# A change to a kernel

A Trainium2 kernel in Tile. Each change is traced through the code before it is run; then its result is given, and at the end why.

## The inputs

From the reference program:

~~~python
D_MODEL = 1024
BATCH = 1
SEQ = 1024
DEPTH = 1
GRID_W = 64
D_MIX = 2 * D_MODEL
SSM_HEADS = 16
SSM_HEAD_DIM = 64
D_SSM = SSM_HEADS * SSM_HEAD_DIM
SSM_GROUPS = 2
HEADS_PER_GROUP = SSM_HEADS // SSM_GROUPS
D_STATE = 128
D_CONV = 5
CHUNK = 128
CONV_DIM = D_SSM + 2 * SSM_GROUPS * D_STATE
NA_HEADS = 16
NA_HEAD_DIM = 64
D_NA = NA_HEADS * NA_HEAD_DIM
NA_MAX_ROWS = 8
NA_COLS = 16
D_FF = 4 * D_MODEL
PROJ_DIM = D_SSM + CONV_DIM + 2 * SSM_HEADS + 3 * D_NA
EPS = 1e-5
kernel_name = "hymba_ssd_natten_sqrelu_block"
_drawn_inputs = setup_inputs
def setup_inputs(seed: int = 0) -> dict:
    key = jax.random.key(seed)
    ks = jax.random.split(key, 20)
    f32 = jnp.float32
    L = DEPTH
    nrm = lambda k, shape, s: jax.random.normal(k, shape, f32) * s
    dt0 = jnp.exp(jax.random.uniform(ks[4], (L, 2, SSM_HEADS), f32, np.log(1e-3), np.log(1e-1)))
    dt_bias = dt0 + jnp.log(-jnp.expm1(-dt0))
    a_log = jnp.log(jax.random.uniform(ks[5], (L, 2, SSM_HEADS), f32, 1.0, 16.0))
    return {
        "x": jax.random.normal(ks[0], (BATCH, SEQ, D_MODEL), f32),
        "norm_mix_w": 1.0 + nrm(ks[1], (L, D_MODEL), 0.02),
        "w_in": nrm(ks[2], (L, D_MODEL, PROJ_DIM), D_MODEL ** -0.5),
        "conv_w": nrm(ks[3], (L, D_CONV, CONV_DIM), D_CONV ** -0.5),
        "conv_b": nrm(ks[6], (L, CONV_DIM), 0.02),
        "dt_bias_fwd": dt_bias[:, 0],
        "dt_bias_bwd": dt_bias[:, 1],
        "a_log_fwd": a_log[:, 0],
        "a_log_bwd": a_log[:, 1],
        "d_skip": 1.0 + nrm(ks[7], (L, SSM_HEADS), 0.02),
        "ssm_norm_w": 1.0 + nrm(ks[8], (L, D_SSM), 0.02),
        "q_norm_w": 1.0 + nrm(ks[9], (L, NA_HEAD_DIM), 0.02),
        "k_norm_w": 1.0 + nrm(ks[10], (L, NA_HEAD_DIM), 0.02),
        "rel_pos_bias": nrm(ks[11], (L, NA_HEADS, 2 * NA_MAX_ROWS - 1, 2 * NA_COLS - 1), 0.1),
        "w_out": nrm(ks[12], (L, D_MIX, D_MODEL), D_MIX ** -0.5),
        "norm_mlp_w": 1.0 + nrm(ks[13], (L, D_MODEL), 0.02),
        "w_mlp_in": nrm(ks[14], (L, D_MODEL, D_FF), D_MODEL ** -0.5),
        "w_mlp_out": nrm(ks[15], (L, D_FF, D_MODEL), D_FF ** -0.5),
    }
def setup_inputs(seed=0):
    import zlib
    import numpy as np
    out = dict(_drawn_inputs(seed))
    spreads = {}
    factors = {'norm_mix_w': 2.885,
     'conv_b': 2.881,
     'd_skip': 8.0,
     'ssm_norm_w': 5.012,
     'q_norm_w': 8.0,
     'k_norm_w': 8.0,
     'rel_pos_bias': 6.867,
     'norm_mlp_w': 3.349}
    for name, (base, spread) in spreads.items():
        noise = np.random.default_rng([zlib.crc32(name.encode()), seed]).standard_normal(out[name].shape)
        drawn = base * np.exp(spread * noise) if base else spread * noise
        out[name] = __import__('jax').numpy.asarray(drawn.astype(out[name].dtype))
    for name, factor in factors.items():
        out[name] = (out[name] * factor).astype(out[name].dtype)
    return out
~~~

## The kernel

This version passes the check below. Parts that the changes do not touch are left out, as marked.

~~~python
from contextlib import ExitStack, contextmanager
from functools import partial
import numpy as np
import concourse.bass as bass
import concourse.tile as tile
from concourse import mybir
from concourse._compat import with_exitstack
F32 = mybir.dt.float32
F32R = mybir.dt.float32r
BF16 = mybir.dt.bfloat16
I32 = mybir.dt.int32
AF = mybir.ActivationFunctionType
ALU = mybir.AluOpType
PSUM = bass.MemoryType.PSUM
DRAM = bass.MemoryType.DRAM
P = 128
T = 1024
D = 1024
NT = T // P
KD = D // P
PROJ = 5664
OFF_Z, OFF_X, OFF_DT, OFF_Q, OFF_K, OFF_V = 0, 1024, 2560, 2592, 3616, 4640
DFF = 4096
EPS = 1e-5
NEG = -1.0e30
HD = 64
# ... lines 27 to 73 left out
):
    nc = tc.nc
    mul, add, sub = ALU.mult, ALU.add, ALU.subtract
    cp = ctx.enter_context(tc.tile_pool(name="cp", bufs=1))
    wp = ctx.enter_context(tc.tile_pool(name="wp", bufs=1))
    ps = ctx.enter_context(tc.tile_pool(name="ps", bufs=1, space=PSUM))
    dr = ctx.enter_context(tc.tile_pool(name="dr", bufs=1, space=DRAM))
    phase = {}
    def enter_phase(ph, i, mm, extra):
        phase["ps"] = ph.enter_context(
            tc.tile_pool(name=f"ps{i}", bufs=1, space=PSUM, reuse_waits="tile")
# ... lines 85 to 91 left out
        if extra:
            wx = ph.enter_context(tc.tile_pool(name=f"wx{i}", bufs=1, reuse_waits="tile"))
            phase["w"] += [wx] * extra
            phase["r"] += [wx] * 2
    def ps_mm(name="mm"):
        return phase["ps"].tile([P, 512], F32, tag="mm", name=name, bufs=phase["mm"])
    def ps_tp(name="tp"):
        return ps.tile([P, 512], F32, tag="tp", name=name, bufs=2)
    def ps_s(name="s"):
        return ps.tile([P, 512], F32, tag="s", name=name, bufs=2)
    def ps_v(name="v"):
        return phase["ps"].tile([P, 512], F32, tag="v", name=name, bufs=phase["v"])
    q_dr = dr.tile([2, 2, 4, P, T], F32, name="q_dr")
    k_dr = dr.tile([2, 2, 4, P, T], F32, name="k_dr")
    v_dr = dr.tile([NT, P, 16, 2, HD], F32, name="v_dr")
    sz_dr = dr.tile([NT, P, D], F32, name="sz_dr")
    xs_dr = dr.tile([NT, P, D], F32, name="xs_dr")
    steps = [(c, g) for g in range(2) for c in range(NT)]
    seg_dr = {s: dr.tile([P, 2, 512], F32, name=f"seg_dr{s[0]}{s[1]}") for s in steps}
    sb_dr = {s: dr.tile([P, 512], F32, name=f"sb_dr{s[0]}{s[1]}") for s in steps}
    y_dr = dr.tile([NT, P, D], F32, name="y_dr")
    na_dr = dr.tile([NT, P, D], F32, name="na_dr")
    rd_dr = dr.tile([8, 16, P], F32, name="rd_dr")
    cum_dr = dr.tile([2, P, P], F32, name="cum_dr")
    t2_dr = dr.tile([16, 16, 8, 384], F32, name="t2_dr")
    t1_dr = dr.tile([16, 8, 31, 24], F32, name="t1_dr")
    ident = cp.tile([P, P], F32, name="ident")
    half = cp.tile([P, 8], F32, name="half")
    nc.gpsimd.memset(half, -0.5)
    def load_raw(view, n=1024):
        rpool = phase["r"][phase["m"] % len(phase["r"])]
        phase["m"] += 1
        raw = rpool.tile(
            [P, 1024], F32, tag="wraw", name="wraw", bufs=phase["r"].count(rpool)
        )
        dst = raw[:, 0:n]
        if len(view.shape) == 3:
            dst = dst.rearrange("p (a f) -> p a f", a=view.shape[1])
        nc.sync.dma_start(dst, view)
        return raw
    def split_raw(raw, lo_eng, n=1024):
        pool = phase["w"][phase["n"] % len(phase["w"])]
        phase["n"] += 1
        hi, lo = (
            pool.tile([P, 1024], F32R, tag=t, name=t, bufs=phase["w"].count(pool))
            for t in ("wh", "wl")
        )
        split_to((hi[:, 0:n], lo[:, 0:n]), raw[:, 0:n], lo_eng)
        return hi, lo
    def load_w(view, lo_eng, n=1024):
        return split_raw(load_raw(view, n), lo_eng, n)
    def load_w_nat(src, r0, nk, c0, lo_eng):
        tiles = []
        for k2 in range(nk // 2):
            v = src[r0 + 256 * k2 : r0 + 256 * (k2 + 1), c0 : c0 + 512]
            tiles.append(load_w(v.rearrange("(a p) f -> p a f", p=P), lo_eng))
        def get(k):
            hi, lo = tiles[k // 2]
            s = slice((k % 2) * 512, (k % 2) * 512 + 512)
            return hi[:, s], lo[:, s]
        return get
    def load_w_col(src, c0, n, lo_eng):
        v = src[:, c0 : c0 + n]
        hi, lo = load_w(v.rearrange("(k p) f -> p k f", p=P), lo_eng, KD * n)
        def get(k):
            s = slice(k * n, (k + 1) * n)
            return hi[:, s], lo[:, s]
        return get
    def mm3(pt, ah, al, bh, bl, first, last):
        nc.tensor.matmul(pt, lhsT=ah, rhs=bh, start=first, stop=False)
        nc.tensor.matmul(pt, lhsT=ah, rhs=bl, start=False, stop=False)
        return nc.tensor.matmul(pt, lhsT=al, rhs=bh, start=False, stop=last)
    def split_to(hl, src, eng):
        nc.scalar.activation(hl[0], src, AF.Copy)
        eng.tensor_tensor(hl[1], src, hl[0].bitcast(F32), op=sub)
    def split_from_psum(hi, lo, src, scalar=None):
        if scalar is None:
            top = nc.scalar.activation(hi, src, AF.Copy)
            nc.vector.tensor_tensor(lo, src, hi.bitcast(F32), op=sub)
        else:
            top = nc.scalar.activation(hi, src, AF.Copy, scale=scalar)
            nc.vector.scalar_tensor_tensor(
                lo, src, scalar, hi.bitcast(F32), op0=mul, op1=sub
            )
        return top
    def to_grid(dst, h):
        v = dst.rearrange("p (i b j) -> p b i j", b=8, j=8)
        return v[:, 4 * h : 4 * h + 4]
    def from_blocks(src):
        return src.rearrange("p (b i j) -> p b i j", b=4, j=8)
    def inv_rms(pool, ss, n, width, tag):
        r = pool.tile([P, width], F32, tag=tag, name=tag, bufs=2)
        nc.gpsimd.tensor_scalar(r, ss, 1.0 / n, EPS, op0=mul, op1=add)
        nc.gpsimd.tensor_tensor(r, r, half[:, 0:width], op=ALU.pow)
        return r
    with ExitStack() as ph:
        enter_phase(ph, 1, 3, 1)
        hp = ph.enter_context(tc.tile_pool(name="hp", bufs=1))
        hTh = hp.tile([P, KD, T], F32R, name="hTh")
        hTl = hp.tile([P, KD, T], F32R, name="hTl")
        sp = ph.enter_context(tc.tile_pool(name="sp", bufs=1, side="right"))
        bT = sp.tile([P, 2, T], F32, name="bT")
        cT = sp.tile([P, 2, T], F32, name="cT")
        bNh = sp.tile([P, NT, 2, P], F32R, name="bNh")
        bNl = sp.tile([P, NT, 2, P], F32R, name="bNl")
        acum = sp.tile([P, 2, NT, 16], F32, name="acum")
        c1 = sp.tile([P, 2, NT, 16], F32, name="c1")
        e1 = sp.tile([P, 2, NT, 16], F32, name="e1")
        ed = sp.tile([P, 2, NT, 16], F32, name="ed")
        wd = sp.tile([P, 2, NT, 16], F32, name="wd")
        dt = sp.tile([P, 2, NT, 16], F32, name="dt")
        rcol = cp.tile([P, NT], F32, name="rcol")
        p1 = ExitStack()
        rp = p1.enter_context(tc.tile_pool(name="rp", bufs=1, side="right", reuse_waits="tile"))
        rrow = rp.tile([P, T], F32, name="rrow")
        with ExitStack() as p0:
            xp = p0.enter_context(tc.tile_pool(name="xp", bufs=8, side="right", reuse_waits="tile"))
            ssq = rp.tile([P, NT], F32, name="ssq")
            nrow = xp.tile([KD, P], F32, name="nrow", bufs=1)
            ncol = rp.tile([P, KD], F32, name="ncol")
            xb = x[0].rearrange("(i b j) d -> i b j d", b=8, j=8)
            xts = [xp.tile([P, D], F32, tag="xt", name="xt") for _ in range(NT)]
            early = {}
            def early_w(*fts):
                for ft in fts:
                    early[ft] = load_w_col(w_in[0], OFF_X + ft * P, P, nc.gpsimd)
            nc.sync.dma_start(ident, cst_d[:, 0:P])
            nc.sync.dma_start(nrow, norm_mix_w[0].rearrange("(k p) -> k p", p=P))
            for h in range(2):
# ... lines 221 to 227 left out
                if h == 0:
                    cst = sp.tile([P, 3, P], F32, name="cst")
# ... lines 230 to 235 left out
                for k in range(KD):
                    pt = (ps_tp, ps_s)[k % 2]("ptn")
                    for j, t in enumerate(ts):
                        nc.tensor.transpose(
                            pt[:, j * P : (j + 1) * P], xts[t][:, k * P : (k + 1) * P], ident
# ... lines 241 to 251 left out
                dg = rp.tile([P, 4, P], F32, tag="zs", name="dg", bufs=2)
# ... lines 253 to 261 left out
        prow = sp.tile([82, P], F32, name="prow", bufs=1)
# ... lines 263 to 270 left out
        pcol = cp.tile([P, 82], F32, name="pcol")
# ... lines 272 to 275 left out
        lmask = sp.tile([P, P], I32, name="lmask")
        nc.sync.dma_start(lmask, lmask_d)
        dsk = sp.tile([P, 16], F32, name="dsk")
        nc.sync.dma_start(dsk, d_skip.partition_broadcast(P)[:, 0, :])
        def proj_col(get, m, h, pt):
            for k in range(KD):
                wh, wl = get(k)
                s = (slice(None), k, slice(h * 512, (h + 1) * 512))
                mm3(pt[0:m, :], wh, wl, hTh[s], hTl[s], k == 0, k == KD - 1)
        def hb(v):
            return v.unsqueeze(2).broadcast_to([P, 8, HD])
        def h8(v):
            return v.rearrange("p (e d) -> p e d", d=HD)
        with ExitStack() as px:
            qp = px.enter_context(tc.tile_pool(name="qp", bufs=2, side="right", reuse_waits="tile"))
            def decays():
                wraw = qp.tile([P, KD, 32], F32, tag="smxr", name="wraw", bufs=1)
# ... lines 293 to 295 left out
                wdt = qp.tile([P, KD, 2, 32], F32R, tag="xn", name="wdt")
# ... lines 297 to 300 left out
                dtT = qp.tile([P, T], F32, tag="acc", name="dtT")
                for h in range(2):
                    pt = ps_mm("pdt")
                    s = slice(h * 512, (h + 1) * 512)
                    for k in range(KD):
                        for i, ht in enumerate((hTh, hTl)):
                            nc.tensor.matmul(
                                pt[0:64],
# ... lines 309 to 324 left out
                bias = qp.tile([P, 2, 16], F32, name="bias", bufs=1)
                nega = qp.tile([P, 2, 16], F32, name="nega", bufs=1)
# ... lines 327 to 331 left out
                def tmp(name):
                    return qp.tile(sm, F32, tag="sm" + name, name=name, bufs=1)
                def bc(a):
                    return a.unsqueeze(2).broadcast_to(sm)
# ... lines 336 to 380 left out
                cum = qp.tile([P, 256], F32, name="cum", bufs=1)
# ... lines 382 to 384 left out
            def xbc(fts):
                todo = []
                for ft in fts:
                    eng = nc.gpsimd if ft > 7 else nc.vector
                    get = early.get(ft) or load_w_col(w_in[0], OFF_X + ft * P, P, eng)
                    ub = qp.tile([P, T + 4], F32, tag="ub", name="ub", bufs=4)
# ... lines 391 to 405 left out
            def conv(ft, ub):
                def tap(k):
                    return pcol[:, k * 12 + ft : k * 12 + ft + 1]
                acc = qp.tile([P, T], F32, tag="acc", name="acc")
# ... lines 410 to 416 left out
                for k in range(1, 5):
                    nc.vector.scalar_tensor_tensor(
                        acc, ub[:, k : k + T], tap(k), acc, op0=mul, op1=add
                    )
                dst = acc if ft < 8 else (bT, cT)[(ft - 8) // 2][:, ft % 2, :]
                nc.scalar.activation(dst, acc, AF.Silu)
                if ft >= 10:
                    return
                xn = qp.tile([P, NT, P], F32, tag="xn", name="xn") if ft < 8 else None
                for g in range(2):
# ... lines 427 to 435 left out
                    if ft < 8:
                        nc.scalar.copy(xn[:, 4 * g : 4 * g + 4, :], pv)
                    else:
                        s = (slice(None), slice(4 * g, 4 * g + 4), ft - 8)
                        split_from_psum(bNh[s], bNl[s], pv)
# ... lines 441 to 449 left out
        zp = p1.enter_context(tc.tile_pool(name="zp", bufs=2, side="right", reuse_waits="tile"))
# ... lines 451 to 454 left out
        def in_order():
# ... lines 456 to 459 left out
            for ins in traced[start:]:
                if ins.engine in behind:
                    tc.add_manual_dep(
# ... lines 463 to 470 left out
        def t512(tag, bufs, dt=F32, n=512):
            return pool["p"].tile([P, n], dt, tag=tag, name=tag, bufs=bufs)
        cols = [OFF_Z, OFF_Z + 512]
        cols += [off + 512 * g for g in range(2) for off in (OFF_Q, OFF_K, OFF_V)]
        raws, tiles = {}, {}
        def raw_loads(j):
            raws[j] = [
                load_raw(
                    w_in[0][256 * k : 256 * (k + 1), cols[j] : cols[j] + 512].rearrange(
                        "(a p) f -> p a f", p=P
                    )
                )
                for k in range(4)
            ]
            tiles[j] = []
        def w_splits(j, n):
            for _ in range(n):
                tiles[j].append(split_raw(raws[j].pop(0), nc.vector))
        late = []
        out_pt = {}
        def piece(k):
            j, b = divmod(k, 8)
            pt = out_pt[k] = ps_mm("pz" if j < 2 else "pq")
            for i in range(KD):
                if i == 4:
                    while late:
                        late.pop(0)()
                hi, lo = tiles[j][i // 2]
                w = slice((i % 2) * 512, (i % 2) * 512 + 512)
                s = (slice(None), i, slice(b * P, (b + 1) * P))
                mm3(pt, hTh[s], hTl[s], hi[:, w], lo[:, w], i == 0, i == KD - 1)
        szb = sz_dr.rearrange("c p f -> (c p) f").rearrange("(i b j) f -> i b j f", b=8, j=8)
        turning, stores = {}, []
        def kind(k):
            return "z" if k < 16 else "qkv"[(k // 8 - 2) % 3]
        def leave(k):
            if not 0 <= k < 64:
                return
            j, b = divmod(k, 8)
            g = j if j < 2 else (j - 2) // 3
            pt, rt = out_pt.pop(k), rcol[:, b : b + 1]
            if j < 2:
                zs = rp.tile([P, 512], F32, tag="zs", name="zs", bufs=2)
                nc.scalar.activation(zs, pt, AF.Silu, scale=rt)
                stores.append(partial(nc.scalar.dma_start, szb[:, b, :, g * 512 : g * 512 + 512], zs))
            elif kind(k) == "v":
                hl = hp.tile([P, 8, 2, HD], F32R, tag="hl", name="hl", bufs=2)
                split_from_psum(hl[:, :, 0], hl[:, :, 1], h8(pt), rt)
                stores.append(
                    partial(nc.scalar.dma_start, v_dr[b, :, 8 * g : 8 * g + 8], hl.bitcast(F32))
                )
            else:
                qn = hp.tile([P, 512], F32, tag="qn", name="qn", bufs=2)
                nc.scalar.activation(qn, pt, AF.Square, scale=rt)
                ss = hp.tile([P, 8], F32, tag="sq", name="sq", bufs=2)
                nc.vector.tensor_reduce(ss, h8(qn), axis=mybir.AxisListType.X, op=add)
                turning[k] = [qn, inv_rms(hp, ss, HD, 8, "rq"), pt, rt]
        def scale(k):
            if k in turning:
                qn, r, pt, rt = turning[k]
                nc.vector.scalar_tensor_tensor(h8(qn), h8(pt), rt, hb(r), op0=mul, op1=mul)
                def turn():
                    tp = ps_tp("ptq")
                    for i in range(4):
                        s = slice(i * P, (i + 1) * P)
                        nc.tensor.transpose(tp[:, s], qn[:, s], ident)
                    turning[k].append(tp)
                late.append(turn)
        def split_turned(k):
            if k in turning:
                tp = turning.pop(k)[-1]
                j, b = divmod(k, 8)
                to, w = (q_dr, 80) if kind(k) == "q" else (k_dr, 81)
                hl = hp.tile([P, 2, 512], F32R, tag="hl", name="hl", bufs=2)
                split_from_psum(hl[:, 0], hl[:, 1], tp, pcol[:, w : w + 1])
# ... lines 546 to 552 left out
                    )
                )
        seg_at = {k: n for n, k in enumerate((1, 2, 4, 5, 7, 8, 10, 11, 13, 14))}
        seg_at.update({18 + (3 * n) // 2: n + 10 for n in range(22)})
        rbs = {}
        def seg_of(n):
            return n // 16, n // 2 % NT, n % 2
        def seg_load(n):
            g, c, q = seg_of(n)
            rb = pool["p"].tile([P, 2, 4, P], F32, tag="rb", name="rb", bufs=pool["rb"])
            r0 = c * 16 + 8 * g + 4 * q
            nc.sync.dma_start(
                rb.rearrange("p d h s -> p d (h s)"),
                cum_dr[:, r0 : r0 + 4, :].rearrange("d h s -> d (h s)").partition_broadcast(P),
            )
            rbs[n] = rb
        def seg_subtract(n):
            g, c, q = seg_of(n)
            h0 = 8 * g + 4 * q
            rb = rbs[n]
            seg = pool["p"].tile([P, 4, P], F32, tag="seg", name="seg", bufs=pool["seg"])
            for d, to in enumerate((seg, rb[:, 1])):
                nc.gpsimd.tensor_tensor(
                    to,
                    rb[:, d],
                    c1[:, d, c, h0 : h0 + 4].unsqueeze(2).broadcast_to([P, 4, P]),
                    op=sub,
                )
            rbs[n] = rb, seg
        def seg_select(n):
            g, c, q = seg_of(n)
            rb, seg = rbs.pop(n)
            nc.vector.copy_predicated(
                seg, lmask.unsqueeze(1).broadcast_to([P, 4, P]), rb[:, 1]
            )
            stores.append(
                partial(nc.scalar.dma_start, seg_dr[c, g][:, q], seg.rearrange("p h s -> p (h s)"))
            )
        back = [(NT - 1 - n % 7, n // 7) for n in range(14)]
        bxs, bhl, bpS, blast = {}, {}, {}, {}
        def weigh(d, c, g, xs, bufs):
            xw = t512("xw", bufs)
            hs = slice(8 * g, 8 * g + 8)
            nc.gpsimd.tensor_tensor(h8(xw), h8(xs), hb(wd[:, d, c, hs]), op=mul)
            return xw
        def x_split(xw, bufs):
            hl = [t512(f"x{i}", bufs, F32R) for i in "hl"]
            split_to(hl, xw, nc.vector)
            return hl
        def back_product(m):
            c, g = back[m]
            bpS[m] = ps_s("pS")
            mm3(bpS[m], bNh[:, c, g, :], bNl[:, c, g, :], *bhl.pop(m), True, True)
        def back_decay(m):
            c, g = back[m]
            new = t512("bst", 2)
            if g in blast:
                dec = ed[:, 1, c, 8 * g : 8 * g + 8]
                nc.gpsimd.tensor_tensor(h8(new), h8(blast[g]), hb(dec), op=mul)
            return new
        def back_add(m, new):
            c, g = back[m]
            if g in blast:
                nc.vector.tensor_tensor(new, new, bpS.pop(m), op=add)
            else:
                nc.vector.tensor_copy(new, bpS.pop(m))
            blast[g] = new
            stores.append(partial(nc.scalar.dma_start, sb_dr[c - 1, g], new))
        begin = {20 + (5 * n) // 2: n for n in range(16)}
        X = {n: {} for n in range(16)}
        st, ahead = {}, {}
        def at(k, off):
            n = begin.get(k - off)
            return [] if n is None else [(n, *steps[n], X[n])]
        def loads(n, c, g, v):
            v["xs"] = t512("xs", 2)
            nc.sync.dma_start(v["xs"], xs_dr[c, :, g * 512 : (g + 1) * 512])
            v["gm"] = []
            for q in range(2):
                gm = pool["p"].tile([P, 4, P], F32, tag=f"gm{q}", name="gm", bufs=2)
                nc.sync.dma_start(gm.rearrange("p h s -> p (h s)"), seg_dr[c, g][:, q])
                v["gm"].append(gm)
            if c < NT - 1:
                v["sb"] = t512("sb", 1)
                nc.sync.dma_start(v["sb"], sb_dr[c, g])
        def exps(n, c, g, v):
            for gm in v["gm"]:
                nc.scalar.activation(gm, gm, AF.Exp)
            v["c"] = [t512(f"c{i}", 2, F32R, P) for i in "hl"]
            split_to(v["c"], cT[:, g, c * P : (c + 1) * P], nc.vector)
            if c < NT - 1:
                v["b"] = [t512(f"b{i}", 1, F32R) for i in "hl"]
                split_to(v["b"], v["sb"], nc.vector)
                v["x"] = x_split(v["xw"], 1)
        def products(n, c, g, v):
            cs = slice(c * P, (c + 1) * P)
            v["pcb"] = ps_tp("pcb")
            nc.tensor.matmul(
                v["pcb"][:, 0:P], lhsT=bT[:, g, cs], rhs=cT[:, g, cs], start=True, stop=True
            )
            if c < NT - 1:
                v["pS"] = ps_s("pS")
                mm3(v["pS"], bNh[:, c, g, :], bNl[:, c, g, :], *v["x"], True, True)
                v["pyb"] = ps_s("py")
                mm3(v["pyb"], *v["c"], *v["b"], True, True)
        def forward_product(n, c, g, v):
            if c > 0:
                v["pyf"] = ps_s("py")
                mm3(v["pyf"], *v["c"], *ahead[g], True, True)
        def state_decay(n, c, g, v):
            if 0 < c < NT - 1:
                dec = ed[:, 0, c, 8 * g : 8 * g + 8]
                nc.gpsimd.tensor_tensor(h8(st[g]), h8(st[g]), hb(dec), op=mul)
        def state_add(n, c, g, v):
            if c == NT - 1:
                return
            if c == 0:
                st[g] = t512("st", 1)
                nc.vector.tensor_copy(st[g], v["pS"])
            else:
                nc.vector.tensor_tensor(st[g], st[g], v["pS"], op=add)
        def state_split(n, c, g, v):
            if c < NT - 1:
                ahead[g] = [t512(f"s{i}", 1, F32R) for i in "hl"]
                split_to(ahead[g], st[g], nc.vector)
        def carried(d, c, g, py):
            yo = t512("yo", 2)
            e = e1[:, d, c, 8 * g : 8 * g + 8]
            nc.vector.tensor_tensor(h8(yo), h8(py), hb(e), op=mul)
            return yo
        def diagonal(n, c, g, v):
            hs = slice(8 * g, 8 * g + 8)
            cb, jk = v["pcb"][:, 0:P], v["pcb"][:, P : 2 * P]
            cd = t512("cd", 2, n=1)
            nc.vector.scalar_tensor_tensor(jk, cb, 1.0, ident, op0=mul, op1=mul, accum_out=cd)
            cf = t512("cf", 2, n=8)
            nc.vector.scalar_tensor_tensor(cf, dt[:, 1, c, hs], cd, dsk[:, hs], op0=mul, op1=add)
            v["y"] = t512("y1", 2)
            nc.gpsimd.tensor_tensor(h8(v["y"]), h8(v["xs"]), hb(cf), op=mul)
        def decayed(n, c, g, v):
            cb = v["pcb"][:, 0:P].unsqueeze(1).broadcast_to([P, 4, P])
            for gm in v["gm"]:
                nc.vector.tensor_tensor(gm, gm, cb, op=mul)
        def within(n, c, g, v):
            v["pd"] = ps_v("pd")
            for e in range(8):
                nc.tensor.matmul(
                    v["pd"][:, e * HD : (e + 1) * HD],
                    lhsT=v["gm"][e // 4][:, e % 4, :],
                    rhs=v["xs"][:, e * HD : (e + 1) * HD],
                    start=True,
                    stop=True,
                )
        def gate_load(n, c, g, v):
            v["sz"] = t512("sz", 1)
            nc.sync.dma_start(v["sz"], sz_dr[c, :, g * 512 : (g + 1) * 512])
        def gate(n, c, g, v):
            y = v["y"]
            nc.vector.tensor_tensor(y, y, v["pd"], op=add)
            nc.vector.tensor_tensor(y, y, v["sz"], op=mul)
        def norm(n, c, g, v):
            ss = t512("ss", 2, n=1)
            nc.scalar.activation(v["sz"], v["y"], AF.Square, accum_out=ss)
            v["r"] = inv_rms(pool["p"], ss, 512, 1, "ry")
        def put_y(n, c, g, v):
            y = v["y"]
            nc.scalar.activation(y, y, AF.Copy, scale=v["r"])
            nc.scalar.dma_start(y_dr[c, :, g * 512 : (g + 1) * 512], y)
            v.clear()
        def slot(k):
            j, b = divmod(k, 8)
            if k < 64:
                if b == 0 and j:
                    w_splits(j, 1)
                piece(k)
            else:
                while late:
                    late.pop(0)()
            if b == 1 and j < 7:
                raw_loads(j + 1)
            for a in at(k, -2):
                loads(*a)
            for a in at(k, 3):
                gate_load(*a)
            if k < 14:
                c, g = back[k]
                bxs[k] = t512("xs", 3)
                nc.sync.dma_start(bxs[k], xs_dr[c, :, g * 512 : (g + 1) * 512])
            if k in seg_at:
                seg_load(seg_at[k])
            for f in [stores.pop(0) for _ in range(len(stores))]:
                f()
            m = k - 2
            seg = seg_at.get(k - 2)
            if m in bxs:
                xw = weigh(1, *back[m], bxs.pop(m), 2)
            new = back_decay(k - 4) if k - 4 in bpS else None
            for n, c, g, v in at(k, -1):
                if c < NT - 1:
                    v["xw"] = weigh(0, c, g, v["xs"], 1)
            for a in at(k, 1):
                state_decay(*a)
            for a in at(k, 2):
                state_add(*a)
            for n, c, g, v in at(k, 3):
                if c > 0:
                    v["yf"] = carried(0, c, g, v["pyf"])
            for n, c, g, v in at(k, 2):
                if c < NT - 1:
                    v["yb"] = carried(1, c, g, v["pyb"])
            if new is not None:
                back_add(k - 4, new)
            leave(k - 1)
            split_turned(k - 3)
            for a in at(k, 5):
                put_y(*a)
            for a in at(k, 4):
                gate(*a)
            for a in at(k, 2):
                diagonal(*a)
                n, c, g, v = a
                if c < NT - 1:
                    nc.gpsimd.tensor_tensor(v["y"], v["y"], v["yb"], op=add)
            for n, c, g, v in at(k, 3):
                if c > 0:
                    nc.gpsimd.tensor_tensor(v["y"], v["y"], v["yf"], op=add)
            scale(k - 1)
            for a in at(k, 4):
                norm(*a)
            if seg is not None:
                seg_subtract(seg)
            for a in at(k, 2):
                decayed(*a)
                state_split(*a)
            for a in at(k, 0):
                exps(*a)
            if m in range(14):
                bhl[m] = x_split(xw, 2)
                late.append(partial(back_product, m))
            if seg is not None:
                seg_select(seg)
            for a in at(k, 0):
                late.append(partial(products, *a))
            for a in at(k, 1):
                late.append(partial(forward_product, *a))
            for a in at(k, 2):
                late.append(partial(within, *a))
            if b == 7 and j < 7:
                w_splits(j + 1, 3)
        raw_loads(0)
        w_splits(0, 4)
        pool.update(p=zp, rb=3, seg=3)
        for k in range(67):
            if k == 18:
                p1.close()
                qp = p2.enter_context(
                    tc.tile_pool(name="qs", bufs=2, side="right", reuse_waits="tile")
                )
                pool.update(p=qp, rb=2, seg=2)
                zt = qp.tile([P, 192], F32, tag="y1", name="zt")
                nc.gpsimd.memset(zt, 0.0)
# ... lines 814 to 829 left out
    ORD = (1, 2, 6, 5, 7, 3, 4)
    def chain(pt, ah, al, bh, bl, first, last):
        for a, b, f, l in ((ah, bh, first, False), (ah, bl, False, False), (al, bh, False, last)):
            nc.tensor.matmul(pt, lhsT=a, rhs=b, start=f, stop=l, skip_group_check=True)
    ring = {"raw": 0, "hl": 0}
    def ring_tile(key, pools, tags, dts):
        n = ring[key]
        ring[key] += 1
        pool = pools[n % len(pools)]
        return [
            pool.tile([P, 1024], d, tag=t, name=t, bufs=pools.count(pool))
            for t, d in zip(tags, dts)
        ]
    x2_dr = dr.tile([NT, P, D], F32, name="x2_dr")
    act_dr = [dr.tile([7, P, 4, 512], F32, name=f"act_dr{i}") for i in range(4)]
    x2s = ExitStack()
    x2p = x2s.enter_context(tc.tile_pool(name="x2p", bufs=1, reuse_waits="tile"))
    x2 = x2p.tile([P, NT, D], F32, name="x2")
    b0s = ExitStack()
    with ExitStack() as ph:
        enter_phase(ph, 2, 2, 0)
        b0 = b0s.enter_context(
            tc.tile_pool(name="b0", bufs=2, side="right", reuse_waits="tile")
        )
        pa = ExitStack()
        yp, cb, yt, b1, ap = (
            pa.enter_context(
                tc.tile_pool(name=n, bufs=2, side="right", reuse_waits="tile")
# ... lines 858 to 860 left out
        nam = cb.tile([P, 7 * P], F32, name="nam", bufs=1)
        nc.sync.dma_start(nam, namask_d)
        def split_na(yh, yl, y, eng):
            nc.scalar.activation(yh, y, AF.Copy)
            eng.tensor_tensor(yl, y, yh.bitcast(F32), op=sub)
        def w_out_part(part, yt):
            for f in range(4 * part + len(yt), 4 * part + 4):
                yl = yp.tile([P, T], F32R, tag="yl", name="yl", bufs=4)
                yh = yp.tile([P, T], F32R, tag="yh", name="yh", bufs=4)
                yf = yl.bitcast(F32)
                if f < 8:
# ... lines 872 to 884 left out
                    for h in range(2):
# ... lines 886 to 888 left out
                        )
                else:
                    nc.sync.dma_start(yf, na_dr[f - 8])
                    split_na(yh, yl, yf, nc.gpsimd)
# ... lines 893 to 910 left out
        def fill(n=1):
            while filler and n:
                try:
                    next(filler[0])
                    n -= 1
                except StopIteration:
                    filler.pop(0)
        kls = {}
        def load_qkv(p):
            bp = (b0, b1)[p % 2]
            q = bp.tile([P, 2, T], F32R, tag="q", name="q", bufs=1)
# ... lines 922 to 927 left out
            k = bp.tile([P, 2, T], F32R, tag="k", name="k", bufs=1)
# ... lines 929 to 932 left out
            if p < 2:
                kls[p] = bp.tile([P, 2, T], F32R, tag="kl", name="kl", bufs=1)
# ... lines 935 to 940 left out
            v = bp.tile([P, NT, 2, P], F32R, tag="v", name="v", bufs=1)
# ... lines 942 to 946 left out
        def bias_for(h):
            raw = cb.tile([P, 384], F32, tag="braw", name="braw", bufs=1)
            nc.sync.dma_start(raw, t2_dr[h].rearrange("i j k -> (i j) k"))
            mb = cb.tile([P, 7 * P], F32, tag="mb", name="mb")
# ... lines 951 to 960 left out
        pth = ap.tile([P, NT, 3, P], F32R, name="pth", bufs=1)
        ptl = ap.tile([P, NT, 3, P], F32R, name="ptl", bufs=1)
        def attend(hh, mb, q, k, kl, v, yT, den, late):
            hp = slice(HD * hh, HD * hh + HD)
            nmx = ap.tile([P, 8], F32, tag="nmx", name="nmx")
            pv = [ps_v("pv0"), None]
            def weigh(g):
                b0, b1 = max(g - 1, 0), min(g + 2, NT)
                for i in range(2):
                    c0, c1 = max(b0, 4 * i), min(b1, 4 * i + 4)
                    if c0 >= c1:
                        continue
                    first, last = g == 3 * i, g == 4 + 3 * i
                    if first and i:
                        pv[1] = ps_v("pv1")
                    for pt in (pth, ptl):
                        pvm = nc.tensor.matmul(
                            pv[i][:, (c0 - 4 * i) * P : (c1 - 4 * i) * P],
                            lhsT=v[:, g, hh],
                            rhs=pt[:, g, c0 - g + 1 : c1 - g + 1, :],
                            start=first and pt is pth,
                            stop=last and pt is ptl,
                            skip_group_check=True,
                        )
                    if last:
                        yo = to_grid(yT[hp], i)
                        nc.scalar.copy(yo, from_blocks(pv[i][0:HD]))
                        nc.vector.tensor_tensor(
                            yo, yo, from_blocks(pv[i][HD:P]), op=add
                        )
                return pvm
            for b in range(NT):
                g0, g1 = max(b - 1, 0), min(b + 2, NT)
                m = g1 - g0
                n = m * P
                o = (3 if b == 0 else 5 if b == NT - 1 else 0) * P
                qs, ks = slice(b * P, (b + 1) * P), slice(g0 * P, g1 * P)
                pt = ps_s("psc")
# ... lines 999 to 1004 left out
                pr = ap.tile([P, 384], F32, tag="pr", name="pr", bufs=4)
# ... lines 1006 to 1035 left out
                if b > 2:
                    weigh(b - 3)
                if b == 3 and late:
                    late.pop()()
                done[0] += 1
# ... lines 1041 to 1046 left out
        def divide(p, yT, den):
# ... lines 1048 to 1051 left out
            rd = ap.tile([16, P], F32, tag="rd", name="rd", bufs=1)
            nc.scalar.copy(rd, pt[0:16, 0:P])
            nc.sync.dma_start(rd_dr[p], rd)
            rb = ap.tile([P, T], F32, tag="rb", name="rb", bufs=1)
# ... lines 1056 to 1067 left out
            else:
                hl = b0.tile([P, 2, T], F32R, tag="kl", name="hl", bufs=1)
                split_na(hl[:, 0], hl[:, 1], yT, nc.vector)
                last.append((hl[:, 0], hl[:, 1]))
            if p == 6:
                for j, tag in enumerate(("q", "k", "v")):
                    hl = b0.tile([P, 2, T], F32R, tag=tag, name="hl", bufs=1)
# ... lines 1075 to 1082 left out
        for p in range(8):
            q, k, kl, v = load_qkv(p)
            yT = yt.tile([P, T], F32, tag="yT", name="yT", bufs=2)
            den = ap.tile([P, 2, 8], F32, tag="den", name="den")
# ... lines 1087 to 1096 left out
        wq, hA = (
            b0s.enter_context(tc.tile_pool(name=n, bufs=1, side="right", reuse_waits="tile"))
# ... lines 1099 to 1101 left out
        def hc_tile(i, n):
            if i in (5, 6):
                tag = {(6, 0): "q", (6, 1): "k", (5, 0): "v", (5, 1): "kl"}[i, n]
                return b0.tile([P, 4, 512], F32R, tag=tag, name=f"h{i}", bufs=1)
            return hA.tile([P, 4, 512], F32R, tag=f"h{i}{n}", name=f"h{i}")
        def side_pair(i, n):
            t = hA.tile([P, 2, 1024], F32R, tag=f"h{i}{n}", name="wside")
            return t[:, 0], t[:, 1]
        for i in (1, 2, 3):
            hc[i] = [hc_tile(i, n) for n in range(2)]
        np_ = ph.enter_context(tc.tile_pool(name="np", bufs=2, reuse_waits="tile"))
        wb = np_.tile([P, D], F32, name="wb2", bufs=1)
        nc.sync.dma_start(wb, norm_mlp_w.partition_broadcast(P)[:, 0, :])
        h1 = []
        for k2 in range(2):
            raw = wp.tile([P, 1024], F32, tag="wraw", name="wraw", bufs=2)
# ... lines 1118 to 1124 left out
        def get1(k):
            s = slice((k % 2) * 512, (k % 2) * 512 + 512)
            return h1[k // 2][0][:, s], h1[k // 2][1][:, s]
        def turned(src, i, t, tag):
            pt = tag("ptn")
            for j in range(4):
                nc.tensor.transpose(pt[:, j * P : (j + 1) * P], src[:, j * P : (j + 1) * P], ident)
            s = (slice(None), slice(None), slice(t * P, t * P + P))
            split_from_psum(hc[i][0][s], hc[i][1][s], pt.rearrange("p (j t) -> p j t", j=4))
# ... lines 1134 to 1147 left out
        before = None
        for t in range(NT):
            xt = x2[:, t, :]
            for h, get in enumerate((get0, get1)):
                pt = ps_mm("po")
                s = slice(t * P, (t + 1) * P)
# ... lines 1154 to 1159 left out
            jk = np_.tile([P, D], BF16, tag="jk", name="jk", bufs=1)
            ss = np_.tile([P, 1], F32, tag="ss", name="ss")
            nc.scalar.activation(jk, xt, AF.Square, accum_out=ss)
            r = inv_rms(np_, ss, D, 1, "r0")
            nc.vector.scalar_tensor_tensor(xt, xt, r, wb, op0=mul, op1=mul)
            if before is not None:
                factors(before)
            before = t
    raws, hls = [wp] * 2 + [wq] * 6, [wp] * 3
    def raw_tile():
        return ring_tile("raw", raws, ("wraw",), (F32,))[0]
    def w_split(src, eng):
        hl = ring_tile("hl", hls, ("wh", "wl"), (F32R, F32R))
        split_to(hl, src, eng)
        return hl
    with ExitStack() as ph:
        phase["ps"] = ph.enter_context(
            tc.tile_pool(name="ps3", bufs=1, space=PSUM, reuse_waits="tile")
# ... lines 1178 to 1180 left out
        def t_factor(i):
            hc[i] = [hc_tile(i, n) for n in range(2)]
            for t in range(4):
                u, v = x2[:, t, :], x2[:, t + 4, :]
                src = {6: v[:, 512:1024], 5: u[:, 0:512], 7: v[:, 0:512], 4: u[:, 512:1024]}[i]
                turned(src, i, t, ps_s)
        class Block:
            def __init__(self, fb):
                self.fb = fb
                self.a = {}
                self.load("11")
                self.X = [ps_mm("px1") for _ in range(2)]
                self.w = {}
# ... lines 1194 to 1206 left out
            def split(self, i, hl=None):
# ... lines 1208 to 1218 left out
                if hl is None:
                    self.w[i] = w_split(src, nc.gpsimd)
                else:
                    split_to(hl, src, nc.gpsimd)
                    self.w[i] = hl
            def product(self, i):
                if i == 2:
                    self.Y = [ps_tp("py1") for _ in range(2)]
                elif i == 5:
                    self.Y = [ps_s("pz1") for _ in range(2)]
                self.to = self.X if i in (1, 6, 7, 4) else self.Y
                wh, wl = self.w[i]
                hh, hl = hc[i]
                for j in range(2):
                    for k in range(4):
                        s = slice(k * 256 + j * P, k * 256 + j * P + P)
                        chain(
                            self.to[j], wh[:, s], wl[:, s], hh[:, k], hl[:, k],
                            i in (1, 2, 5) and k == 0, k == 3,
                        )
            def tiles(self):
                cA, cB, sA, sB = (
                    hq.tile([P, 2, 2, 512], F32, tag="q", name="cq", bufs=4) for _ in range(4)
                )
                self.c = {1: cA[:, 0], 2: cA[:, 1], 3: cB[:, 0], 4: cB[:, 1]}
                self.s = sA[:, 0], sA[:, 1], sB[:, 0]
            def store(self, i, src):
                (nc.gpsimd if self.fb == 7 else nc.sync).dma_start(
                    act_dr[self.fb // 2][i - 1, :, 2 * (self.fb % 2) : 2 * (self.fb % 2) + 2, :],
                    src,
                )
            def sums(self, i):
                c11, c12, c21, c22 = (self.c[n] for n in (1, 2, 3, 4))
                for j, pt in enumerate(self.to):
                    if i in (1, 6, 5):
                        nc.scalar.copy({1: c11, 6: c12, 5: c22}[i][:, j], pt)
                    elif i == 4:
                        nc.scalar.activation(c21[:, j], pt, AF.Relu)
                    else:
                        c = {2: c11, 7: c22, 3: c12}[i][:, j]
                        nc.vector.tensor_tensor(c, c, pt, op=add)
# ... lines 1260 to 1296 left out
        hq = ph.enter_context(tc.tile_pool(name="hq", bufs=1, reuse_waits="tile"))
        for fb in range(8):
            kb = (k0, k1)[fb] if fb < 2 else Block(fb)
            kb.load("12", "21", "22")
            kb.tiles()
            for i in ORD:
                if i not in kb.w:
                    kb.split(i)
                if not (i == 1 and fb < 2 or i == 2 and fb == 0):
                    kb.product(i)
                elif i == 1:
                    kb.to = kb.X
                else:
                    kb.to = kb.Y
                kb.sums(i)
    b0s.close()
    with ExitStack() as ph:
        phase["ps"] = ph.enter_context(
            tc.tile_pool(name="ps4", bufs=1, space=PSUM, reuse_waits="tile")
        )
        rb, wy, x0, ra, a2, a1, ar_ = (
            ph.enter_context(tc.tile_pool(name=n, bufs=1, side="right", reuse_waits="tile"))
            for n in ("rb", "wy", "x0", "ra", "a2", "a1", "ar")
        )
        x1, a3 = (
            ph.enter_context(tc.tile_pool(name=n, bufs=1, reuse_waits="tile")) for n in ("x1", "a3")
        )
        acc = [p.tile([P, NT // 2, D], F32, name="acc") for p in (x0, x1)]
# ... lines 1325 to 1330 left out
        def raw_of(n):
            if n in ("11", "21"):
                return ring_tile("raw", raw_a, ("wraw",), (F32,))[0]
            return ring_tile("rb", raw_b, ("wraw",), (F32,))[0]
        def a_load(fb, i, u):
            ar = ar_.tile([P, 1024], F32, tag="ar", name="ar", bufs=4)
            nc.sync.dma_start(
                ar.rearrange("p (a t) -> p a t", a=2), act_dr[fb][i - 1, :, 2 * u : 2 * u + 2, :]
            )
            return ar
        def a_split(ar):
            pool = ahl[ring["ahl"] % 6]
            ring["ahl"] += 1
            t = pool.tile([P, 2, 1024], F32R, tag="ahl", name="ahl", bufs=2)
            split_to((t[:, 0], t[:, 1]), ar, nc.vector)
            return t[:, 0], t[:, 1]
        for fb in range(4):
# ... lines 1348 to 1368 left out
            X = [ps_mm("px2") for _ in range(4)]
            Y = [ps_tp("py2"), ps_tp("py2"), ps_s("py2"), ps_s("py2")]
            for i in ORD:
# ... lines 1372 to 1389 left out
                if i == 5:
                    Y = [ps_tp("pz2"), ps_tp("pz2"), ps_s("pz2"), ps_s("pz2")]
# ... lines 1392 to 1411 left out
_INS = [
# ... lines 1413 to 1431 left out
def kernel(**inputs):
# ... lines 1433 to 1440 left out
    for name, a in given + list(shaped):
        arrays[name] = a
        args.append(
            nc.dram_tensor(name, a.shape, mybir.dt.from_np(a.dtype), kind="ExternalInput").ap()
        )
    args.append(nc.dram_tensor("out_0_dram", (1, T, D), F32, kind="ExternalOutput").ap())
# ... lines 1447 to 1451 left out
~~~

## The check

Each version is built for the chip and then run in the instruction-level simulator with its race detector on. The run must end, and the outputs must be finite and agree with the reference within bounds. A version can fail by a data race, a semaphore race, a deadlock, NaN or inf, wrong values, a read of memory that it has not written, or a refusal by the build. The simulator fills memory that was never written with NaN and refuses most reads of bytes that still belong to an earlier tile. Tile gives a tile its slot at its first write; tiles of one tag take their slots in the order in which the code first writes them, while other ready work may be reordered; a deadlock over slots is found when the kernel is built.

## Change 1, to the kernel above

~~~diff
--- before.py
+++ after.py
@@ -471,7 +471,7 @@
         def t512(tag, bufs, dt=F32, n=512):
             return pool["p"].tile([P, n], dt, tag=tag, name=tag, bufs=bufs)
         cols = [OFF_Z, OFF_Z + 512]
-        cols += [off + 512 * g for g in range(2) for off in (OFF_Q, OFF_K, OFF_V)]
+        cols += [off + 512 * g for g in range(2) for off in (OFF_Q, OFF_V, OFF_K)]
         raws, tiles = {}, {}
         def raw_loads(j):
             raws[j] = [
@@ -502,7 +502,7 @@
         szb = sz_dr.rearrange("c p f -> (c p) f").rearrange("(i b j) f -> i b j f", b=8, j=8)
         turning, stores = {}, []
         def kind(k):
-            return "z" if k < 16 else "qkv"[(k // 8 - 2) % 3]
+            return "z" if k < 16 else "qvk"[(k // 8 - 2) % 3]
         def leave(k):
             if not 0 <= k < 64:
                 return
@@ -553,7 +553,8 @@
                     )
                 )
         seg_at = {k: n for n, k in enumerate((1, 2, 4, 5, 7, 8, 10, 11, 13, 14))}
-        seg_at.update({18 + (3 * n) // 2: n + 10 for n in range(22)})
+        slots = (18, 20, 22, *range(24, 32), 32, 34, 36, 38, 40, 42, 44, 46, 48, 49, 50)
+        seg_at.update({k: n + 10 for n, k in enumerate(slots)})
         rbs = {}
         def seg_of(n):
             return n // 16, n // 2 % NT, n % 2
@@ -618,7 +619,8 @@
                 nc.vector.tensor_copy(new, bpS.pop(m))
             blast[g] = new
             stores.append(partial(nc.scalar.dma_start, sb_dr[c - 1, g], new))
-        begin = {20 + (5 * n) // 2: n for n in range(16)}
+        starts = (20, 22, 25, 27, 30, 32, 35, 38, 40, 42, 44, 47, 50, 52, 55, 57)
+        begin = {k: n for n, k in enumerate(starts)}
         X = {n: {} for n in range(16)}
         st, ahead = {}, {}
         def at(k, off):
@@ -632,18 +634,19 @@
                 gm = pool["p"].tile([P, 4, P], F32, tag=f"gm{q}", name="gm", bufs=2)
                 nc.sync.dma_start(gm.rearrange("p h s -> p (h s)"), seg_dr[c, g][:, q])
                 v["gm"].append(gm)
+        def back_load(n, c, g, v):
             if c < NT - 1:
                 v["sb"] = t512("sb", 1)
                 nc.sync.dma_start(v["sb"], sb_dr[c, g])
         def exps(n, c, g, v):
             for gm in v["gm"]:
                 nc.scalar.activation(gm, gm, AF.Exp)
+        def operands(n, c, g, v):
             v["c"] = [t512(f"c{i}", 2, F32R, P) for i in "hl"]
             split_to(v["c"], cT[:, g, c * P : (c + 1) * P], nc.vector)
             if c < NT - 1:
                 v["b"] = [t512(f"b{i}", 1, F32R) for i in "hl"]
                 split_to(v["b"], v["sb"], nc.vector)
-                v["x"] = x_split(v["xw"], 1)
         def products(n, c, g, v):
             cs = slice(c * P, (c + 1) * P)
             v["pcb"] = ps_tp("pcb")
@@ -730,8 +733,10 @@
                     late.pop(0)()
             if b == 1 and j < 7:
                 raw_loads(j + 1)
+            for a in at(k, -1):
+                loads(*a)
             for a in at(k, -2):
-                loads(*a)
+                back_load(*a)
             for a in at(k, 3):
                 gate_load(*a)
             if k < 14:
@@ -747,11 +752,9 @@
             if m in bxs:
                 xw = weigh(1, *back[m], bxs.pop(m), 2)
             new = back_decay(k - 4) if k - 4 in bpS else None
-            for n, c, g, v in at(k, -1):
+            for n, c, g, v in at(k, 0):
                 if c < NT - 1:
                     v["xw"] = weigh(0, c, g, v["xs"], 1)
-            for a in at(k, 1):
-                state_decay(*a)
             for a in at(k, 2):
                 state_add(*a)
             for n, c, g, v in at(k, 3):
@@ -779,13 +782,26 @@
             scale(k - 1)
             for a in at(k, 4):
                 norm(*a)
+            if b == 7 and j < 7:
+                w_splits(j + 1, 2)
+            for a in at(k, 2):
+                decayed(*a)
             if seg is not None:
                 seg_subtract(seg)
-            for a in at(k, 2):
-                decayed(*a)
+            for a in at(k, 3):
                 state_split(*a)
+            for a in at(k, 1):
+                state_decay(*a)
             for a in at(k, 0):
                 exps(*a)
+                if k - 2 not in begin:
+                    operands(*a)
+                n, c, g, v = a
+                if c < NT - 1:
+                    v["x"] = x_split(v["xw"], 1)
+            for a in at(k, -1):
+                if k - 1 in begin:
+                    operands(*a)
             if m in range(14):
                 bhl[m] = x_split(xw, 2)
                 late.append(partial(back_product, m))
@@ -798,11 +814,11 @@
             for a in at(k, 2):
                 late.append(partial(within, *a))
             if b == 7 and j < 7:
-                w_splits(j + 1, 3)
+                w_splits(j + 1, 1)
         raw_loads(0)
         w_splits(0, 4)
         pool.update(p=zp, rb=3, seg=3)
-        for k in range(67):
+        for k in range(68):
             if k == 18:
                 p1.close()
                 qp = p2.enter_context(
~~~

### Trace

1. The hunks in order.
- `cols` and `kind`: weight column order q,k,v becomes q,v,k. Touches `w_in` columns, `q_dr`/`k_dr`/`v_dr`, tags `hl`, `qn`, `tp`.
- `slots`: seg trips 10..31 move. Touches tags `rb` and `seg` (2 each from k=18) and `seg_dr`.
- `starts`: step 7 goes 37→38, step 10 goes 45→44.
- `loads` splits into `loads` (xs, gm; one slot before begin) and `back_load` (sb; two before).
- `exps` splits: `operands` (c, b) stands apart and `x` is split at the call.
- `weigh` moves from begin-1 to begin; `state_decay` stays at begin+1 but later in the slot; `state_split` goes to begin+3.
- `w_splits(j+1,3)` becomes 2 early and 1 late; `decayed` now precedes `seg_subtract`.
- 67 trips become 68.

2. Column order. j=2..7 is now q,v,k,q,v,k, and `"qvk"[(k // 8 - 2) % 3]` gives the same sequence. `g = (j - 2) // 3` gives 0,0,0,1,1,1, so v at j=3 and j=6 has g 0 and 1. The store destination in `split_turned` is left out; the printed part picks `q_dr`/80 or `k_dr`/81 by `kind`. Nothing printed ties it to the old j.

3. Does the last k piece reach DRAM? Piece 63 is now k. `leave(63)` and `scale(63)` run in slot 64, its `turn` at the start of slot 65, `split_turned(63)` in slot 66, and its store is appended there. The flush stands before that point in a slot, so it needs slot 67, and `range(68)` supplies it. In slot 67, j=8 and b=3: no raw loads, no splits, and `leave(66)` returns. Step 15 begins at 57 and ends with `put_y` in 62.

4. `hl` where q meets v: slot 25 makes hl for v 24 and for q 22. The two earlier tiles were stored by flushes in slots 24 and 25, the latter before `leave`. Slot 26 repeats this. Both shapes are 4096 bytes per partition.

5. Is `seg_dr` written before gm is read? The count of `slots` is 3+8+8+3 = 22. Trip n loads at s, selects at s+2 and stores at s+3, after `loads` in that slot. So s+3 ≤ begin-2 is needed for trip 2n+1. Step 5: trip 11 at 20, 23 ≤ 30. Step 8: trip 17 at 28, 31 ≤ 38. Step 10: trip 21 at 32, 35 ≤ 42. Step 13: trip 27 at 44, 47 ≤ 50. Step 14: trip 29 at 48, 51 ≤ 53. Step 15: trip 31 at 50, 53 ≤ 55. Steps 6, 7, 9, 11 and 12 have more room. Every read is traced after its write.

6. Do consecutive seg slots 24..31 deadlock on `rb`, with 2 buffers? In slot 26 the load of the third tile is traced before the subtract and select of the tile loaded at 24. The DMA must wait for that select. The select needs rb from slot 24 and the `seg` buffer whose store was flushed in 25 or earlier. Vector and GpSimd work before it in slot 26 reads only DMAs traced earlier: `operands(3)` uses sb loaded in 25, and xs and gm for step 3 are issued ahead of `seg_load`. No edge returns to the waiting load, even if Sync runs in trace order. The same holds at 50 with 48. `seg` tiles at 26, 27, 28: the third needs the store of the first, flushed in 27.

The edges of `in_order` are partly left out; same-engine trace order, the strict reading, is what is tested here.

7. `xs`, `gm0`, `gm1`, 2 buffers each: first written at begin-1, last read by `within`, traced in the piece of begin+3. The smallest two-step distance is 4 (38→42 and 40→44), so the new load falls in slot begin+3, where `piece(k)` comes first. At distance 5 there is one slot to spare.

8. `sb`, 1 buffer: `back_load(1)` in slot 20 waits for `operands(0)` later in slot 20, which needs only sb from 18 and `cT`. No cycle. Where the previous step lies 2 back (steps 1,3,5,8,9,10,13,15), `operands` runs at begin-1; the tests `k - 2 not in begin` and `k - 1 in begin` choose exactly one call per step. The source `sb_dr` has its last store flushed in slot 18 (m=13, added in 17), and that is for g=1, read far later.

9. `bh`/`bl`, 1 buffer: `operands(9)` in slot 41 overwrites what `products(8)` reads; that product is traced in piece 41, ahead. Can piece 41's late work wait on Vector work behind `operands(9)`? `pyb8` needs the bank of `pyf7`, freed by `carried` in slot 41, earlier in it. `pcb8` needs the bank of turn 38, freed by `split_turned(38)` in slot 41, also earlier. For step 10 in slot 43, `pS9` and `pyb9` need banks freed in 42 and `pcb9` needs turn 40's, freed before `operands`. No cycle. `ch`/`cl`, 2 buffers: last read in the piece of begin+2, rewritten no sooner than begin+3.

10. Recurrence of `st`. Take steps 8 and 9, begin 40 and 42. `state_add(8)` in 42, `state_split(8)` in 43, then `state_decay(9)` in 43, below the split in text. The split therefore reads the undecayed state. `forward_product(9)` is traced in piece 44 and finds `ahead[1]`. Steps 9 and 10: add 44, split 45, decay(10) 45, add(10) 46; the forward product of 10 is in piece 46. Does `state_split(n)` overwrite `sh`/`sl` before `forward_product(n)` reads them? That product is in piece begin+2, the split in begin+3. `state_add` still follows `state_decay` by one slot.

11. `xw`: written at begin on GpSimd from SBUF operands, and read by `x_split` further down the same slot. Its xs came one slot earlier. `v["x"]` and `v["c"]` exist before `products` is queued. `xh`/`xl` are rewritten at least two slots on, after piece begin+1.

12. `w_splits`: 2+1, then 1 at b=0, is four. Suppose four wh/wl pairs exist (`enter_phase` is partly left out). The first two splits in slot 8j+7 wait for matmuls i=0..3, traced before `late` at i==4. A late `pcb` or `turn` may wait for `decayed`, which now follows those splits; it still closes, as i≤3 does not depend on `late`. The third split waits for i=5, after `late`, and stays last, behind everything `late` waits for: `state_add`, `carried`, `split_turned`, `decayed`.

13. Others. `y1`, 2 buffers: from begin+2 to the store in begin+5; reuse at begin+6 at the earliest. `sz`, 1 buffer: begin+3 to begin+4, next at +5. `pd`: piece begin+3, `gate` at begin+4. No tile size or tag is new. GpSimd receives no PSUM operand, in keeping with the Trainium skill's PSUM page, which bars it from PSUM.

14. Weighing. The riskiest new access is the third `rb` load in consecutive slots, closed by `seg_select` depending only on earlier loads; next is `state_decay` against `state_split`, closed by their text order. The store of piece 63 is closed by `range(68)`. No fault was found. The forecast is that the version passes, with the remainder resting on the left-out edges of `in_order` and the tail of `split_turned`.

Verdict before the run: it passes the check (chance of passing: 84 in 100).

### Result

The version passed the check. It also gave the right result on a Trainium2 chip.

## Why change 1 passed

A near version produced NaN or inf:

~~~text
NonfiniteError: k_dr_67 has 8192 nan elements, 12.5%
~~~

From that version to this one:

~~~diff
--- before.py
+++ after.py
@@ -819,5 +819,5 @@
         w_splits(0, 4)
         pool.update(p=zp, rb=3, seg=3)
-        for k in range(67):
+        for k in range(68):
             if k == 18:
                 p1.close()
~~~

The tightest place is the end of the slot loop. With `"qvk"` the last eight pieces, 56 to 63, are k; before the change they were v, whose store is queued by `leave(63)` in slot 64 and flushed in slot 65. A k piece takes longer. `leave(63)` and `scale(63)` run in slot 64, its `turn` at the start of slot 65, and `split_turned(63)` in slot 66. There the store is queued, by lines that are left out of the print, after `for f in [stores.pop(0) for _ in range(len(stores))]` has already run. Only slot 67 flushes it, and `for k in range(68)` supplies that slot.

The near version ends with `range(67)`, so slot 66 is its last and the store into `k_dr` is never issued. Its message fits: 8192 of 65536 elements is 12.5%, one block in eight. Likely the counted access is 64 head rows by 1024 tokens, with the 128 tokens of `b` = 7 missing; the load itself is not printed. The simulator's NaN in unwritten memory makes the gap visible.

The rule comes from the code: a queued `partial` acts only if a later slot pops it. The other moves hold as traced, for example `state_split` at offset 3 stands before `state_decay` at offset 1 in the same slot. The passing version gave the right result on a chip; no chip run of the near version is shown.

The trace in hindsight. Step 3 decided it: it followed piece 63 through slots 64, 65 and 66 and closed on `range(68)`, the exact line the near version lacks. Step 5 is false in "Steps 6, 7, 9, 11 and 12 have more room": against the limit of begin-2, steps 5, 8 and 10 have 7 spare slots, while steps 6, 7, 9, 11 and 12 have 6, 7, 7, 6 and 5. They have more room only than steps 13, 14 and 15, with 3, 2 and 2. The order of write before read still holds.

Step 1 is false in "seg trips 10..31 move": trips 10, 16, 17, 25 and 26 keep their slots 18, 27, 28, 40 and 42, and nothing later rests on it. Step 12 rested on a guess, "Suppose four wh/wl pairs exist". Steps 2 and 6 left the store in `split_turned` and the edges of `in_order` open. The pass shows no deadlock or wrong value from these in this version.

To carry over. When a reordering puts a kind of work with a longer queue of delayed steps last in a software-pipelined loop, follow the final item slot by slot to its store, noting whether the flush stands before or after the line that queues it. Then compare the slot needed with the loop's bound.
